# Splitting of the pointwise-conv weight units into high and low parts: moved from GpSimd to ScalarE and VectorE inside the conv loops

A Trainium2 kernel in raw Bass, reviewed for correctness before it was run.

## The reference

~~~python
import math
import jax, jax.numpy as jnp
from jax import lax
import numpy as np
D_MODEL = 1024
BATCH = 1
SEQ = 1024
DEPTH = 2
DEC_BATCH = 8
DEC_SEQ = 4
PAST_LEN = 256
PAGE_SIZE = 128
N_A_LAYERS = DEPTH // 2
N_B_LAYERS = DEPTH - N_A_LAYERS
N_HEADS = 16
HEAD_DIM = D_MODEL // N_HEADS
CONV_WIDTH = 31
D_FF = 256 * math.ceil(8 * D_MODEL / (3 * 256))
Q_BLOCK = 128
LOGIT_BIAS_INIT = -6.0
RMS_EPS = 1e-6
LN_EPS = 1e-5
kernel_name = 'yoco_conformer_conv_stick_breaking_step'
def rms_norm(x, g):
    xf = x.astype(jnp.float32)
    y = xf * lax.rsqrt(jnp.mean(xf * xf, axis=-1, keepdims=True) + RMS_EPS)
    return (y * g.astype(jnp.float32)).astype(x.dtype)
def layer_norm(x, g, b):
    xf = x.astype(jnp.float32)
    mu = jnp.mean(xf, axis=-1, keepdims=True)
    xc = xf - mu
    y = xc * lax.rsqrt(jnp.mean(xc * xc, axis=-1, keepdims=True) + LN_EPS)
    return (y * g.astype(jnp.float32) + b.astype(jnp.float32)).astype(x.dtype)
def swiglu(h, w_gate, w_up, w_down):
    return (jax.nn.silu(h @ w_gate) * (h @ w_up)) @ w_down
def conformer_conv(h, buf, w_pw1, b_pw1, w_dw, b_dw, ln_g, ln_b, w_pw2, b_pw2):
    a = h @ w_pw1 + b_pw1
    d = a.shape[-1] // 2
    u = a[..., :d] * jax.nn.sigmoid(a[..., d:])
    full = jnp.concatenate([buf.astype(u.dtype), u], axis=1)
    new_buf = full[:, full.shape[1] - (CONV_WIDTH - 1):]
    c = lax.conv_general_dilated(
        full, w_dw[:, None, :].astype(u.dtype), window_strides=(1,), padding='VALID',
        dimension_numbers=('NWC', 'WIO', 'NWC'), feature_group_count=d) + b_dw
    c = jax.nn.silu(layer_norm(c, ln_g, ln_b))
    return c @ w_pw2 + b_pw2, new_buf
def stick_breaking_weights(z, mask):
    log_beta = jax.nn.log_sigmoid(z)
    log_1m = jnp.where(mask, jax.nn.log_sigmoid(-z), 0.0)
    ax = z.ndim - 1
    tail = lax.cumsum(log_1m, axis=ax, reverse=True) - log_1m
    return jnp.where(mask, jnp.exp(log_beta + tail), 0.0)
def stick_breaking_prompt(q, k, v, bias):
    b, t, h, dh = q.shape
    nb = t // Q_BLOCK
    scale = 1.0 / math.sqrt(dh)
    q_blocks = q.reshape(b, nb, Q_BLOCK, h, dh).transpose(1, 0, 2, 3, 4)
    kpos = jnp.arange(t)
    bias_f = bias.astype(jnp.float32)[None, :, None, None]
    def block(args):
        q_blk, start = args
        z = jnp.einsum('bqhd,bkhd->bhqk', q_blk, k,
                       preferred_element_type=jnp.float32) * scale + bias_f
        qpos = start + jnp.arange(Q_BLOCK)
        mask = kpos[None, :] < qpos[:, None]
        a = stick_breaking_weights(z, mask)
        return jnp.einsum('bhqk,bkhd->bqhd', a, v.astype(jnp.float32)).astype(q.dtype)
    out = lax.map(block, (q_blocks, jnp.arange(nb) * Q_BLOCK))
    return out.transpose(1, 0, 2, 3, 4).reshape(b, t, h, dh)
def stick_breaking_sample(q, k_new, v_new, k_past, v_past, bias):
    p = k_past.shape[1]
    tn = q.shape[1]
    scale = 1.0 / math.sqrt(q.shape[-1])
    z = jnp.concatenate([
        jnp.einsum('bqhd,bkhd->bhqk', q, k_past, preferred_element_type=jnp.float32),
        jnp.einsum('bqhd,bkhd->bhqk', q, k_new, preferred_element_type=jnp.float32)],
        axis=-1) * scale + bias.astype(jnp.float32)[None, :, None, None]
    kpos = jnp.arange(p + tn)
    qpos = p + jnp.arange(tn)
    mask = kpos[None, :] < qpos[:, None]
    a = stick_breaking_weights(z, mask)
    out = (jnp.einsum('bhqk,bkhd->bqhd', a[..., :p], v_past.astype(jnp.float32))
           + jnp.einsum('bhqk,bkhd->bqhd', a[..., p:], v_new.astype(jnp.float32)))
    return out.astype(q.dtype)
def setup_inputs(seed: int = 0) -> dict:
    key = jax.random.key(seed)
    ks = jax.random.split(key, 32)
    f32 = jnp.float32
    n_pages = PAST_LEN // PAGE_SIZE
    n_used = DEC_BATCH * n_pages
    n_phys = n_used + max(1, n_used // 4)
    hd = N_HEADS * HEAD_DIM
    def nrm(k, shape, scale=1.0):
        return jax.random.normal(k, shape, f32) * scale
    page_table = jax.random.permutation(ks[5], n_phys)[:n_used].reshape(DEC_BATCH, n_pages).astype(jnp.int32)
    return {
        'x_prompt': nrm(ks[0], (BATCH, SEQ, D_MODEL)),
        'x_sample': nrm(ks[1], (DEC_BATCH, DEC_SEQ, D_MODEL)),
        'state_conv': nrm(ks[2], (N_A_LAYERS, DEC_BATCH, CONV_WIDTH - 1, D_MODEL), 0.5),
        'cache_k': nrm(ks[3], (n_phys, PAGE_SIZE, N_HEADS, HEAD_DIM)),
        'cache_v': nrm(ks[4], (n_phys, PAGE_SIZE, N_HEADS, HEAD_DIM)),
        'page_table': page_table,
        'norm_mix': 1.0 + nrm(ks[6], (DEPTH, D_MODEL), 0.02),
        'norm_ffn': 1.0 + nrm(ks[7], (DEPTH, D_MODEL), 0.02),
        'conv_w_pw1': nrm(ks[8], (N_A_LAYERS, D_MODEL, 2 * D_MODEL), D_MODEL ** -0.5),
        'conv_b_pw1': nrm(ks[9], (N_A_LAYERS, 2 * D_MODEL), 0.02),
        'conv_w_dw': nrm(ks[10], (N_A_LAYERS, CONV_WIDTH, D_MODEL), CONV_WIDTH ** -0.5),
        'conv_b_dw': nrm(ks[11], (N_A_LAYERS, D_MODEL), 0.02),
        'conv_ln_g': 1.0 + nrm(ks[12], (N_A_LAYERS, D_MODEL), 0.02),
        'conv_ln_b': nrm(ks[13], (N_A_LAYERS, D_MODEL), 0.02),
        'conv_w_pw2': nrm(ks[14], (N_A_LAYERS, D_MODEL, D_MODEL), D_MODEL ** -0.5),
        'conv_b_pw2': nrm(ks[15], (N_A_LAYERS, D_MODEL), 0.02),
        'kv_norm': 1.0 + nrm(ks[16], (D_MODEL,), 0.02),
        'w_kv': nrm(ks[17], (D_MODEL, 2 * hd), D_MODEL ** -0.5),
        'w_q': nrm(ks[18], (N_B_LAYERS, D_MODEL, hd), 0.5 * D_MODEL ** -0.5),
        'w_o': nrm(ks[19], (N_B_LAYERS, hd, D_MODEL), hd ** -0.5),
        'b_logit': LOGIT_BIAS_INIT + nrm(ks[24], (N_B_LAYERS, N_HEADS), 0.5),
        'ffn_w_gate': nrm(ks[20], (DEPTH, D_MODEL, D_FF), D_MODEL ** -0.5),
        'ffn_w_up': nrm(ks[21], (DEPTH, D_MODEL, D_FF), D_MODEL ** -0.5),
        'ffn_w_down': nrm(ks[22], (DEPTH, D_FF, D_MODEL), D_FF ** -0.5),
        'final_norm': 1.0 + nrm(ks[23], (D_MODEL,), 0.02),
    }
def reference(x_prompt, x_sample, state_conv, cache_k, cache_v, page_table,
              norm_mix, norm_ffn, conv_w_pw1, conv_b_pw1, conv_w_dw, conv_b_dw,
              conv_ln_g, conv_ln_b, conv_w_pw2, conv_b_pw2, kv_norm, w_kv, w_q, w_o,
              b_logit, ffn_w_gate, ffn_w_up, ffn_w_down, final_norm):
    xp, xs = x_prompt, x_sample
    dec_b, n_pages = page_table.shape
    hd = N_HEADS * HEAD_DIM
    k_past = cache_k[page_table].reshape(dec_b, n_pages * PAGE_SIZE, N_HEADS, HEAD_DIM)
    v_past = cache_v[page_table].reshape(dec_b, n_pages * PAGE_SIZE, N_HEADS, HEAD_DIM)
    def shared_kv(x):
        kv = rms_norm(x, kv_norm) @ w_kv
        b, t = x.shape[0], x.shape[1]
        return (kv[..., :hd].reshape(b, t, N_HEADS, HEAD_DIM),
                kv[..., hd:].reshape(b, t, N_HEADS, HEAD_DIM))
    conv_bufs_p, conv_bufs_s = [], []
    k_p = v_p = k_s = v_s = None
    for l in range(DEPTH):
        if l < N_A_LAYERS:
            prm = (conv_w_pw1[l], conv_b_pw1[l], conv_w_dw[l], conv_b_dw[l],
                   conv_ln_g[l], conv_ln_b[l], conv_w_pw2[l], conv_b_pw2[l])
            zero_buf = jnp.zeros((xp.shape[0], CONV_WIDTH - 1, xp.shape[-1]), xp.dtype)
            hp, bp = conformer_conv(rms_norm(xp, norm_mix[l]), zero_buf, *prm)
            hs, bs = conformer_conv(rms_norm(xs, norm_mix[l]), state_conv[l], *prm)
            conv_bufs_p.append(bp)
            conv_bufs_s.append(bs)
        else:
            if l == N_A_LAYERS:
                k_p, v_p = shared_kv(xp)
                k_s, v_s = shared_kv(xs)
            j = l - N_A_LAYERS
            qp = (rms_norm(xp, norm_mix[l]) @ w_q[j]).reshape(xp.shape[0], xp.shape[1], N_HEADS, HEAD_DIM)
            qs = (rms_norm(xs, norm_mix[l]) @ w_q[j]).reshape(xs.shape[0], xs.shape[1], N_HEADS, HEAD_DIM)
            op = stick_breaking_prompt(qp, k_p, v_p, b_logit[j])
            os_ = stick_breaking_sample(qs, k_s, v_s, k_past, v_past, b_logit[j])
            hp = op.reshape(xp.shape[0], xp.shape[1], hd) @ w_o[j]
            hs = os_.reshape(xs.shape[0], xs.shape[1], hd) @ w_o[j]
        xp = xp + hp
        xs = xs + hs
        xp = xp + swiglu(rms_norm(xp, norm_ffn[l]), ffn_w_gate[l], ffn_w_up[l], ffn_w_down[l])
        xs = xs + swiglu(rms_norm(xs, norm_ffn[l]), ffn_w_gate[l], ffn_w_up[l], ffn_w_down[l])
    y_prompt = rms_norm(xp, final_norm)
    y_sample = rms_norm(xs, final_norm)
    state_conv_prompt = jnp.stack(conv_bufs_p, axis=0)
    state_conv_sample = jnp.stack(conv_bufs_s, axis=0)
    return (y_prompt, y_sample, state_conv_prompt, state_conv_sample, k_p, v_p, k_s, v_s)
_drawn_inputs = setup_inputs
def setup_inputs(seed=0):
    import zlib
    import numpy as np
    out = dict(_drawn_inputs(seed))
    spreads = {}
    factors = {'cache_k': 3.433,
     'norm_ffn': 3.001,
     'conv_ln_g': 3.802,
     'conv_ln_b': 4.125,
     'kv_norm': 8.21,
     'w_q': 2.948,
     'final_norm': 8.446,
     'conv_b_pw2': 4.222}
    for name, (base, spread) in spreads.items():
        noise = np.random.default_rng([zlib.crc32(name.encode()), seed]).standard_normal(out[name].shape)
        drawn = base * np.exp(spread * noise) if base else spread * noise
        out[name] = __import__('jax').numpy.asarray(drawn.astype(out[name].dtype))
    for name, factor in factors.items():
        out[name] = (out[name] * factor).astype(out[name].dtype)
    return out
~~~

## The kernel before

This version passed the check below.

Parts that the change does not touch are left out, as marked.

~~~python
from contextlib import ExitStack
import numpy as np
import concourse.bass as bass
from concourse import mybir
F32 = mybir.dt.float32
F32R = mybir.dt.float32r
I32 = mybir.dt.int32
ALU = mybir.AluOpType
ACT = mybir.ActivationFunctionType
ds = bass.ds
P = 128
D = 1024
KC = D // P
SEQ = 1024
NB, NQ = 8, 4
NS = NB * NQ
T = SEQ + NS
NTG = 3
TG = T // NTG
PT2 = SEQ - 2 * TG
FC = 2816 // P
NG = FC // 2
H, DH = 16, 64
W = 31
PAD = W - 1
PE_TAPS = 7
LATE_PE_TAPS = (8, 16)
LOOP_CHUNKS = KC - 2
CONV_OPS = 2 * (W - PE_TAPS)
def pe_taps(c):
    return LATE_PE_TAPS[c - LOOP_CHUNKS] if isinstance(c, int) and c >= LOOP_CHUNKS else PE_TAPS
def conv_ops_before(c):
    late = range(LOOP_CHUNKS, c) if isinstance(c, int) else ()
    return c * CONV_OPS - 2 * sum(pe_taps(i) - PE_TAPS for i in late)
SLOT = PAD + NQ
RMS_EPS, LN_EPS = 1e-6, 1e-5
RAW, RING = 2, 4
QT = 512
CLIP = 30.0
MASKED = -1e30
DEC_SPLIT = 6
NZ = 4
LEAD = 5
AT_TILES = 3
LN_EXP_SET = 6
PARAMS = [("g_mix0", 8), ("g_ffn0", 8), ("g_kv", 8), ("g_mix1", 8), ("g_ffn1", 8), ("g_final", 8),
          ("b_pw1", 16), ("b_dw", 8), ("ln_g", 8), ("ln_b", 8), ("b_pw2", 8), ("w_dw", 8 * W)]
NPAR = sum(n for _, n in PARAMS)
# ... lines 49 to 51 left out
U_K = U_FFN0 + 3 * FC
U_V = U_K + 8
U_Q = U_V + 8
U_O = U_Q + 8
U_O2 = U_O + 8
U_FFN1 = U_O2 + 8
UNITS = U_FFN1 + 3 * FC
UNITS_CONV = U_PW2
UNITS_ATT = U_O + 2
assert UNITS % 4 == 0 and UNITS_CONV % 4 == 0 and UNITS_ATT % 4 == 0 and U_FFN1 % 4 == 2
HEAD_CHUNKS = (
    ((3, 0, 4),), ((0, 0, 1), (2, 0, 3)), ((5, 2, 4),), ((1, 0, 2), (5, 0, 2)), ((4, 1, 4),), ((6, 3, 4),),
    ((4, 0, 1), (6, 0, 3)), ((7, 4, 4),), ((7, 0, 4),))
NCHUNK = len(HEAD_CHUNKS)
NATT = H * NCHUNK
PAIR = 2 * NCHUNK
REST_TILE = {3: 0, 5: 1, 1: 2, 4: 0, 6: 1, 7: 2}
SMALL_REST = {0: 0, 2: P + 1}
REST_FREE = {0: -2, 1: -7, 2: -2, 3: 0, 4: 1, 5: 4, 7: 4}
OUT_CHUNK = {NCHUNK + 3: 0, PAIR - 1: 1}
# ... lines 72 to 89 left out
PAIR_FIRST, FOUR_FIRST = layer_jobs(2), layer_jobs(4)
PAIR_LAST = [(u, tg) for u in range(KC - 2) for tg in range(NTG)] + \
            [(u, tg) for tg in range(NTG) for u in (KC - 2, KC - 1)]
OUT_JOBS = [(u, tg) for u in range(KC) for tg in range(2)] + [(u, 2) for u in range(KC)]
DEC_SCORES = {j: range(2 * j - 2, 2 * j) for j in range(1, 9)}
DEC_VALUES = {j: range(4 * (j - 12), 4 * (j - 12) + 4) for j in range(12, 16)}
DEC_CUM = 11
GROUP_JOBS = [(cc, tg) for cc in range(2) for tg in range(NTG)]
FIRST_GROUP_JOBS = [(cc, tg) for tg in range(NTG) for cc in range(2)]
def tiles_until(jobs, u, tg=NTG - 1):
    return jobs.index((u, tg)) + 1
def wait_alone(eng, semaphore, value):
    eng.wait_ge(semaphore, value)
    eng.sem_inc(PASSED[0], 1)
def wait_count(eng, semaphore, count):
    if count > 0:
        eng.wait_ge(semaphore, count)
PASSED = [None]
def build(nc, x_t, params, wstream, conv_state, cache_kt, cache_v, page_table, bias_row, bias_dec,
          y_t, u_tail, us_tail, k_t, v_nat, k_scr, q_scr):
    ctx = ExitStack()
    def sem(name):
        return ctx.enter_context(nc.semaphore(name))
    def sb(name, shape, dt=F32, stack=None):
        return (stack or ctx).enter_context(nc.sbuf_tensor(name, shape, dt))
# ... lines 115 to 117 left out
    xl = sb("xl", [P, KC, T], F32R)
    w_raw = sb("w_raw", [P, RAW, KC * P])
    wh = sb("wh", [P, RING, KC * P], F32R)
    wl = sb("wl", [P, RING, KC * P], F32R)
    par = sb("par", [P, NPAR])
    eps = sb("eps", [P, 2])
# ... lines 124 to 169 left out
    q_sb = [q0_sb, q1_sb]
    rest_tiles = [ssq[:], xg[:].rearrange("p a t -> p (a t)"), rstd[:]]
    small_rest = sq[:].rearrange("p a t -> p (a t)")
    mask_src = small_rest[:, 2 * TG - P:2 * TG]
    def rest(seg, first, n):
        if seg.qb in SMALL_REST:
            tile, base = small_rest, SMALL_REST[seg.qb]
        else:
            tile, base = rest_tiles[REST_TILE[seg.qb]], SEQ - (seg.qb + 1) * P
        return tile[:, base + first:base + first + n]
    ubs = [ub, ssq]
    diag_memory = (xg[:].rearrange("p a t -> p (a t)"), rstd)
    def diag(k):
        return diag_memory[k // 8][:, k % 8 * P:(k % 8 + 1) * P]
    banks = [ctx.enter_context(nc.psum_tensor(f"bank{i}", [P, 512], F32)) for i in range(8)]
    A, B, DN = banks[0:3], banks[3:6], banks[6:8]
    Z, TB = banks[0:NZ], banks[NZ:6]
    off = {}
    o = 0
    for name, n in PARAMS:
        off[name] = o
        o += n
    def pcol(name, c):
        if isinstance(c, int):
            return par[:, off[name] + c:off[name] + c + 1]
        return par[:, ds(c + off[name], 1)]
    def tgs(tg):
        return slice(tg * TG, (tg + 1) * TG)
    w_in = [sem(f"w_in{i}") for i in range(RAW)]
    w_hi = sem("w_hi")
    w_split = sem("w_split")
    w_done = sem("w_done")
    x_in = [sem(f"x_in{tg}") for tg in range(NTG)]
    par_in = sem("par_in")
    us_in = sem("us_in")
    consts = sem("consts")
    const_steps = sem("const_steps")
    class Norm:
        def __init__(self, name):
            self.sq = sem(name + "_sq")
            self.ssq = sem(name + "_ssq")
            self.ms = sem(name + "_ms")
            self.ln = sem(name + "_ln")
            self.rstd = sem(name + "_rstd")
            self.xg = sem(name + "_xg")
            self.hi = sem(name + "_hi")
            self.ready = sem(name + "_ready")
    n_mix0, n_ffn0, n_kv, n_ffn1, n_fin = (Norm(n) for n in ("mix0", "ffn0", "kv", "ffn1", "fin"))
    class Requant:
        def __init__(self, name):
            self.rstd = None
            self.xg, self.hi, self.ready = sem(name + "_xg"), sem(name + "_hi"), sem(name + "_ready")
    n_mix1 = Requant("mix1")
    class Glu:
        done = sem("glu_done")
        sig = sem("glu_sig")
        out = sem("glu_out")
        diag = sem("conv_diag")
        taps = sem("conv_taps")
        init = sem("conv_init")
        conv = sem("conv_step")
        saved = [sem("conv_saved0"), sem("conv_saved1")]
        dec_saved = sem("conv_dec_saved")
# ... lines 233 to 310 left out
    def _(sp):
        def load_unit(u):
            wait_alone(sp, w_split, u + 1)
            sp.dma_start(w_raw[:, u % RAW], wstream[u]).then_inc(w_in[u % RAW], 16)
        def load_units(first, last):
            with sp.Fori(0, (last - first) // 4) as it:
                for s in range(4):
                    u = it * 4 + (first + s)
                    wait_alone(sp, w_split, u + 1)
                    sp.dma_start(w_raw[:, (first + s) % RAW], wstream[ds(u, 1)].rearrange("a p n -> (a p) n"))\
                      .then_inc(w_in[(first + s) % RAW], 16)
        load_units(0, UNITS_ATT)
        for n in range(2):
# ... lines 324 to 326 left out
        def load_head(it, e):
# ... lines 328 to 330 left out
            for part in range(2):
                for half in range(2):
                    sp.dma_start(q_sb[e][part][DH * half:DH * half + DH, :].bitcast(F32), q_scr[h, part])\
                      .then_inc(Att.q_in[e], 16)
            wait_count(sp, Att.av, used)
# ... lines 336 to 365 left out
        for n in range(4):
            load_values(n)
        unit = UNITS_ATT + 2
        for j, (u, tg) in enumerate(OUT_JOBS):
            if tg != 1 and unit < min(U_O + u + 5 + (8 if tg == 2 else 0), U_FFN1 + 2):
                load_unit(unit)
                unit += 1
            for n in DEC_SCORES.get(j, ()):
                if n + 4 < 2 * NB:
                    load_keys(n + 4)
            for n in DEC_VALUES.get(j, ()):
                if n + 4 < 2 * NB:
                    load_values(n + 4)
        while unit < U_FFN1 + 2:
            load_unit(unit)
            unit += 1
        load_units(U_FFN1 + 2, UNITS)
    @block.gpsimd
    def _(pool):
        pool.sem_inc(w_split, RAW)
        pool.memset(eps[:, 0:1], RMS_EPS).then_inc(consts, 1)
        pool.memset(eps[:, 1:2], LN_EPS).then_inc(consts, 1)
        pool.memset(mean_w[:], 1.0 / D).then_inc(consts, 1)
        pool.memset(neg_one[:], -1.0).then_inc(consts, 1)
        pool.memset(ident[:], 0.0).then_inc(const_steps, 1)
        pool.memset(neg_tri[:], -1.0).then_inc(const_steps, 1)
        pool.wait_ge(const_steps, 2)
        pool.affine_select(out=ident[:], in_=ident[:], compare_op=ALU.not_equal, fill=1.0, base=0,
                           pattern=[[-1, P]], channel_multiplier=1).then_inc(consts, 1)
        pool.affine_select(out=neg_tri[:], in_=neg_tri[:], compare_op=ALU.is_ge, fill=0.0, base=0,
                           pattern=[[-1, P]], channel_multiplier=1).then_inc(consts, 1)
        pool.memset(ub[:, 0:PAD], 0.0).then_inc(consts, 1)
        def split_unit(u):
            wait_alone(pool, w_in[u % RAW], (u // RAW + 1) * 16)
            wait_alone(pool, w_done, u + 2)
            pool.tensor_copy(wh[:, u % RING], w_raw[:, u % RAW]).then_inc(w_hi, 1)
            pool.wait_ge(w_hi, u + 1)
            pool.tensor_tensor(wl[:, u % RING], w_raw[:, u % RAW], wh[:, u % RING].bitcast(F32), ALU.subtract)\
                .then_inc(w_split, 1)
        def split_units(first, last):
            with pool.Fori(0, (last - first) // 4) as it:
                for s in range(4):
                    u = it * 4 + (first + s)
                    q, r = divmod(first + s, RAW)
                    pool.wait_ge(w_in[r], (it * (4 // RAW) + (q + 1)) * 16)
                    wait_alone(pool, w_done, u + 2)
                    slot = (first + s) % RING
                    pool.tensor_copy(wh[:, slot], w_raw[:, r]).then_inc(w_hi, 1)
                    pool.wait_ge(w_hi, u + 1)
                    pool.tensor_tensor(wl[:, slot], w_raw[:, r], wh[:, slot].bitcast(F32), ALU.subtract)\
                        .then_inc(w_split, 1)
        split_units(0, UNITS_CONV)
        pool.wait_ge(us_in, 16)
        w_all = par[:, off["w_dw"]:off["w_dw"] + KC * W].rearrange("p (c k) -> p c k", k=W)
        taps = q_dec[:].rearrange("p c b q -> p (c b q)").rearrange("p (n c b q) -> p n c b q", n=2, c=KC, b=NB)
        def decode_conv(part, chunks):
            count = part * 2 * W
            shape = [P, chunks.stop - chunks.start, NB, NQ]
            acc = cv[:, chunks, SEQ:T].rearrange("p c (b q) -> p c b q", q=NQ)
            def per_chunk(cols):
                return cols.unsqueeze(2).unsqueeze(3).to_broadcast(shape)
            bias = per_chunk(par[:, off["b_dw"] + chunks.start:off["b_dw"] + chunks.stop])
            pool.wait_ge(Glu.out, 3 + NTG * chunks.stop)
            for k in range(W):
                tap = taps[:, k % 2, chunks]
                if k >= 2:
                    pool.wait_ge(Glu.dec, count + 2 * k - 2)
                pool.tensor_tensor(tap, us[:, chunks, :, k:k + NQ], per_chunk(w_all[:, chunks, k]), ALU.mult)\
                    .then_inc(Glu.dec, 1)
                pool.wait_ge(Glu.dec, count + 2 * k + 1)
                pool.tensor_tensor(acc, tap, bias if k == 0 else acc, ALU.add).then_inc(Glu.dec, 1)
        decode_conv(0, slice(0, DEC_SPLIT))
        decode_conv(1, slice(DEC_SPLIT, KC))
        pool.wait_ge(Glu.dec, 4 * W)
        pool.memset(q_dec[:], 0.0).then_inc(q_zero, 1)
        split_units(UNITS_CONV, UNITS_ATT)
        pool.wait_ge(n_kv.ready, NTG * KC)
        pool.memset(mask_src, MASKED).then_inc(Att.mask_src, 1)
        pool.wait_ge(Att.mask_src, 1)
        pool.affine_select(out=mask_src, in_=mask_src, compare_op=ALU.is_ge, fill=0.0, base=0,
                           pattern=[[1, P]], channel_multiplier=-1).then_inc(Att.mask_src, 1)
        for n in range(2):
# ... lines 448 to 479 left out
        for u in range(U_O + 7, U_FFN1 + 2):
            split_unit(u)
        split_units(U_FFN1 + 2, UNITS)
    @block.scalar
    def _(act):
# ... lines 485 to 490 left out
        act.dma_start(us[:], conv_state).then_inc(us_in, 16)
        act.sem_inc(Glu.saved[0], 16)
        act.sem_inc(Glu.saved[1], 16)
        act.sem_inc(Ffn.hi, 2)
        def square(n, j, tile):
            act.wait_ge(n.ssq, j + 1)
            act.activation(sq[:, j % 2], tile, ACT.Square).then_inc(n.sq, 1)
        def inv_rms(n, tg, bank):
            if tg:
                act.wait_ge(n.rstd, tg)
            act.wait_ge(n.ms, tg + 1)
            act.activation(lnv[:], bank[:, 0:TG], ACT.Ln, bias=eps[:, 0:1]).then_inc(n.ln, 1)
            act.wait_ge(n.ln, tg + 1)
            act.activation(rstd[:, tgs(tg)], lnv[:], ACT.Exp, scale=-0.5).then_inc(n.rstd, 1)
        def split_norm(n, tg):
            for c in range(KC):
                j = tg * KC + c
                act.wait_ge(n.xg, j + 1)
                act.activation(xh[:, c, tgs(tg)], xg[:, j % 3], ACT.Copy).then_inc(n.hi, 1)
        def norm(n, bank_of):
            table(LN_EXP_SET)
            for tg in range(NTG):
                inv_rms(n, tg, bank_of(tg))
                split_norm(n, tg)
        act.wait_ge(consts, 7)
        act.activation(ident_r[:], ident[:], ACT.Copy).then_inc(consts, 1)
        for tg in range(NTG):
            act.wait_ge(x_in[tg], 16)
            for c in range(KC):
                square(n_mix0, tg * KC + c, x[:, c, tgs(tg)])
        norm(n_mix0, lambda tg: A[tg])
        act.wait_ge(par_in, 16)
        act.wait_ge(n_mix0.ready, NTG * KC)
        def conv_chunk(it, u):
            c = it * 2 + u
            taps = pe_taps(c)
            wait_alone(act, Glu.taps, c + 1)
            for k in range(taps):
                mm = act.activation(diag(k), ident[:], ACT.Copy, scale=pcol("w_dw", c * W + (W - taps + k)))
            mm.then_inc(Glu.diag, 1)
            for tg in range(NTG):
                j = it * (2 * NTG) + (u * NTG + tg)
                act.wait_ge(Glu.done, j + 1)
                wait_alone(act, Glu.out, j + 3)
                act.activation(sq[:, tg % 2], B[tg][:, 0:TG], ACT.Sigmoid, bias=pcol("b_pw1", c + KC))\
                   .then_inc(Glu.sig, 1)
            wait_alone(act, Glu.out, it * (2 * NTG) + (u * NTG + 3 + NTG))
            act.dma_start(u_tail[ds(c, 1)].rearrange("a p n -> (a p) n"), ubs[u][:, SEQ:SEQ + PAD])\
               .then_inc(Glu.saved[u], 16)
            wait_alone(act, Glu.taps, c + 2)
            for h in range(2):
                ins = act.activation(cv[:, ds(c, 1), h * QT:(h + 1) * QT].rearrange("p a t -> p (a t)"), DN[h][:],
                                     ACT.Identity, bias=pcol("b_dw", c))
            ins.then_inc(Glu.init, 1)
        with act.Fori(0, LOOP_CHUNKS // 2) as it:
            conv_chunk(it, 0)
            conv_chunk(it, 1)
        conv_chunk(LOOP_CHUNKS // 2, 0)
        conv_chunk(LOOP_CHUNKS // 2, 1)
        act.dma_start(us_tail, us[:]).then_inc(Glu.dec_saved, 16)
        def ln_squares(tg):
            for c in range(KC):
                j = tg * KC + c
                act.wait_ge(Glu.cen, j + 1)
                act.wait_ge(Glu.sqr, j + 1)
                act.activation(sq[:, j % 2], cv[:, c, tgs(tg)], ACT.Square).then_inc(Glu.sq, 1)
        def ln_tail(tg):
            table(LN_EXP_SET)
            act.wait_ge(Glu.sqr, 2 + (tg + 1) * KC)
            if tg:
                act.wait_ge(Glu.rstd, tg)
            act.activation(lnv[:], DN[tg % 2][:, 0:TG], ACT.Ln, bias=eps[:, 1:2]).then_inc(Glu.ln, 1)
            act.wait_ge(Glu.ln, tg + 1)
            act.activation(rstd[:, tgs(tg)], lnv[:], ACT.Exp, scale=-0.5).then_inc(Glu.rstd, 1)
            for c in range(KC):
                j = tg * KC + c
                act.wait_ge(Glu.y, j + 1)
                if j >= 3:
                    act.wait_ge(Glu.ready, j - 2)
                act.activation(xg[:, j % 3], cv[:, c, tgs(tg)], ACT.Silu, bias=pcol("ln_b", c),
                               scale=pcol("ln_g", c)).then_inc(Glu.act, 1)
                act.wait_ge(Glu.act, j + 1)
                act.activation(xh[:, c, tgs(tg)], xg[:, j % 3], ACT.Copy).then_inc(Glu.hi, 1)
        ln_squares(0)
        ln_squares(1)
        ln_tail(0)
        ln_squares(2)
        ln_tail(1)
        ln_tail(2)
# ... lines 580 to 585 left out
        def ffn(f, n_next):
            def tile(it, jj, cc, parity, tg):
# ... lines 588 to 591 left out
                act.wait_ge(f.mul, j + 4)
                act.activation(hh[:, 2 * parity + cc, tgs(tg)], B[jj % 3][:, 0:TG], ACT.Copy).then_inc(f.hi, 1)
            def group(it, parity, jobs=GROUP_JOBS):
                for jj, (cc, tg) in enumerate(jobs):
# ... lines 596 to 612 left out
        def project_out(l, out, scr, stored, scale):
# ... lines 614 to 624 left out
            for j, (c, tg) in enumerate(PAIR_FIRST):
                if c >= 2 and tg == 0:
                    act.wait_ge(stored[c % 2], per_chunk * (c // 2))
                    if out is None:
                        act.wait_ge(q_bd, 2 * (c - 1))
                n = TG if tg < NTG - 1 else PT2
                act.wait_ge(l.done, l.base + j + 1)
                act.activation(stage[:, c % 2, tgs(tg)], banks[j % 6][:, 0:TG], ACT.Copy, scale=scale)
                act.activation(stage_h[:, c % 2, tg * TG:tg * TG + n], banks[j % 6][:, 0:n], ACT.Copy, scale=scale)\
                   .then_inc(l.out, 1)
                if c and tg == NTG - 1:
                    store(c - 1)
            store(KC - 1)
# ... lines 638 to 648 left out
        for j, (c, tg) in enumerate(PAIR_LAST):
            if tg == 0 and c < 2:
                act.wait_ge(k_stored[c], 5 * 16 * (KC // 2))
            elif tg == 0:
                act.wait_ge(v_turn, 3 * (c - 1))
            act.wait_ge(l_v.done, l_v.base + j + 1)
            act.activation(stage[:, c % 2, tgs(tg)], banks[j % 6][:, 0:TG], ACT.Copy).then_inc(l_v.out, 1)
            if tg == NTG - 1 and 0 < c < KC - 1:
                store_values(c - 1)
        for tg in range(NTG):
# ... lines 659 to 670 left out
        def att_evict(g):
            act.wait_ge(Att.turn, g + 1)
            wait_count(act, Att.av, g + 1 - AT_TILES)
            act.activation(at_sb[:, g % AT_TILES], TB[g % 2][:], ACT.Copy).then_inc(Att.at[0], 1)
        def att_out(g):
            it, qt = g // PAIR, OUT_CHUNK[g % PAIR]
            act.wait_ge(Att.av, g + 1)
            act.activation(xh[:, it, qt * QT:(qt + 1) * QT], DN[qt][:], ACT.Copy).then_inc(Att.o_hi, 1)
        act.wait_ge(Att.const, 2)
        for slot in range(-LEAD, NATT):
            if 0 <= slot + 1 < NATT and (slot + 1) % 2 == 0:
                att_evict(slot + 1)
            if slot + LEAD < NATT:
                att_sigmoids(slot + LEAD)
            if slot >= 0 and slot % PAIR in OUT_CHUNK:
                att_out(slot)
        table(LN_EXP_SET)
        def dec_softplus():
# ... lines 689 to 697 left out
        def dec_out():
            act.wait_ge(Dec.pv, 4 + 2 * NB + KC)
            for e in range(2):
                rows = slice(DH * e, DH * e + DH)
                act.activation(xh[rows, :, SEQ:T].rearrange("p c (b q) -> p c b q", q=NQ),
                               DN[0][rows, :].rearrange("p (c b e q) -> p c b e q", c=KC, b=NB, e=2)[:, :, :, e],
                               ACT.Copy).then_inc(Dec.o_hi, 1)
        for j, (u, tg) in enumerate(OUT_JOBS):
            act.wait_ge(l_o.out, l_o.base + j + 7)
# ... lines 707 to 728 left out
    def _(v):
        v.sem_inc(Glu.out, 3)
        v.sem_inc(Glu.conv, 2 * CONV_OPS)
        v.sem_inc(Lin.out, 6)
        v.sem_inc(v_copy, 2)
        v.sem_inc(Ffn.mul, 3)
        v.sem_inc(Ffn.add, 2)
        v.sem_inc(Ffn.lo, 3)
        def clear_ssq(n):
            v.memset(ssq[:], 0.0).then_inc(n.ssq, 2)
# ... lines 739 to 742 left out
        def normalise(n, g_name, tg):
            if n.rstd is not None:
                v.wait_ge(n.rstd, tg + 1)
            for c in range(KC + 1):
# ... lines 747 to 752 left out
                if c:
                    v.wait_ge(n.hi, j)
                    v.tensor_tensor(xl[:, c - 1, tgs(tg)], xg[:, (j - 1) % 3],
                                    xh[:, c - 1, tgs(tg)].bitcast(F32), ALU.subtract).then_inc(n.ready, 1)
        clear_ssq(n_mix0)
        for tg in range(NTG):
            for c in range(KC):
                add_square(n_mix0, tg, tg * KC + c)
        v.wait_ge(par_in, 16)
        for tg in range(NTG):
            normalise(n_mix0, "g_mix0", tg)
        v.wait_ge(us_in, 16)
        v.wait_ge(consts, 7)
        v.memset(ssq[:, 0:PAD], 0.0).then_inc(ub_pad, 1)
        v.wait_ge(ub_pad, 1)
        def glu_rows(half, u):
            c = half * 2 + u
            for tg in range(NTG):
                v.wait_ge(Glu.sig, c * NTG + (tg + 1))
                if tg == 0:
                    v.wait_ge(Glu.saved[u], half * 16 + 16)
                    v.wait_ge(Glu.conv, c * CONV_OPS + CONV_OPS)
                n = TG if tg < NTG - 1 else PT2
                ins = v.scalar_tensor_tensor(out=ubs[u][:, PAD + tg * TG:PAD + tg * TG + n], in0=A[tg][:, 0:n],
                                             scalar=pcol("b_pw1", c), in1=sq[:, tg % 2, 0:n],
                                             op0=ALU.add, op1=ALU.mult)
                if tg == NTG - 1:
                    row = us[:, c, :, PAD:SLOT] if isinstance(c, int) else \
                        us[:, ds(c, 1), :, PAD:SLOT].rearrange("p a b q -> p (a b) q")
                    ins = v.scalar_tensor_tensor(
                        out=row, in0=A[tg][:, PT2:TG].rearrange("p (b q) -> p b q", q=NQ), scalar=pcol("b_pw1", c),
                        in1=sq[:, tg % 2, PT2:TG].rearrange("p (b q) -> p b q", q=NQ), op0=ALU.add, op1=ALU.mult)
                ins.then_inc(Glu.out, 1)
        def conv(half, u):
            c = half * 2 + u
            v.wait_ge(Glu.init, c + 1)
            done = conv_ops_before(c) + 2 * CONV_OPS
            for k in range(W - pe_taps(c)):
                tap = par[:, off["w_dw"] + c * W + k:off["w_dw"] + c * W + k + 1] if isinstance(c, int) else \
                    par[:, ds(c * W + (off["w_dw"] + k), 1)]
                for h in range(2):
                    out = cv[:, c, h * QT:(h + 1) * QT] if isinstance(c, int) else \
                        cv[:, ds(c, 1), h * QT:(h + 1) * QT].rearrange("p a t -> p (a t)")
                    if k:
                        v.wait_ge(Glu.conv, done + (2 * k + h - 1))
                    v.scalar_tensor_tensor(out=out, in0=ubs[u][:, h * QT + k:h * QT + k + QT], scalar=tap, in1=out,
                                           op0=ALU.mult, op1=ALU.add).then_inc(Glu.conv, 1)
        glu_rows(0, 0)
        with v.Fori(0, KC // 2 - 1) as it:
            glu_rows(it, 1)
            conv(it, 0)
            glu_rows(it + 1, 0)
            conv(it, 1)
        glu_rows(KC // 2 - 1, 1)
        conv(KC // 2 - 1, 0)
        conv(KC // 2 - 1, 1)
        def ln_centre(tg):
            v.wait_ge(Glu.mean, tg + 1)
            for c in range(KC):
                v.tensor_tensor(cv[:, c, tgs(tg)], cv[:, c, tgs(tg)], A[tg][:, 0:TG], ALU.subtract)\
                 .then_inc(Glu.cen, 1)
        def ln_scale(tg):
            v.wait_ge(Glu.rstd, tg + 1)
            for c in range(KC + 1):
                j = tg * KC + c
                if c < KC:
                    v.tensor_tensor(cv[:, c, tgs(tg)], cv[:, c, tgs(tg)], rstd[:, tgs(tg)], ALU.mult)\
                     .then_inc(Glu.y, 1)
                if c:
                    v.wait_ge(Glu.hi, j)
                    v.tensor_tensor(xl[:, c - 1, tgs(tg)], xg[:, (j - 1) % 3],
                                    xh[:, c - 1, tgs(tg)].bitcast(F32), ALU.subtract).then_inc(Glu.ready, 1)
        ln_centre(0)
        ln_centre(1)
        ln_scale(0)
        ln_centre(2)
        ln_scale(1)
        ln_scale(2)
        def residual(l, n, bias):
            clear_ssq(n)
            for j, (u, tg) in enumerate(FOUR_FIRST):
                xt = x[:, u, tgs(tg)]
                v.wait_ge(l.done, l.base + j + 1)
                if bias:
                    v.scalar_tensor_tensor(out=xt, in0=banks[j % 6][:, 0:TG], scalar=pcol(bias, u),
                                           in1=xt, op0=ALU.add, op1=ALU.add).then_inc(l.out, 1)
# ... lines 839 to 847 left out
        def ffn(f, n_next):
            def group(it, parity, jobs=GROUP_JOBS):
                for jj, (cc, tg) in enumerate(jobs):
# ... lines 851 to 854 left out
                    v.wait_ge(f.hi, j + 3)
                    slot = 2 * parity + cc
                    v.tensor_tensor(hl[:, slot, tgs(tg)], hidden, hh[:, slot, tgs(tg)].bitcast(F32),
                                    ALU.subtract).then_inc(f.lo, 1)
            def down(it):
                for c in range(KC):
# ... lines 861 to 884 left out
        def stage_lo(l, c, tg):
            n = TG if tg < NTG - 1 else PT2
            v.wait_ge(l.out, l.base + 6 + tiles_until(PAIR_FIRST, c, tg))
            if c >= 2 and tg == 0:
                v.wait_ge(k_stored[c % 2] if l is l_k else q_stored[c % 2], (5 if l is l_k else 4) * 16 * (c // 2))
            cols = slice(tg * TG, tg * TG + n)
            v.tensor_tensor(stage_l[:, c % 2, cols], stage[:, c % 2, cols], stage_h[:, c % 2, cols].bitcast(F32),
                            ALU.subtract).then_inc(kq_lo, 1)
        for c, tg in PAIR_FIRST:
            stage_lo(l_k, c, tg)
# ... lines 895 to 932 left out
        def att_out(g):
            it, qt = g // PAIR, OUT_CHUNK[g % PAIR]
            cols = slice(qt * QT, (qt + 1) * QT)
            v.wait_ge(Att.o_hi, 2 * it + qt + 1)
            v.tensor_tensor(xl[:, it, cols], DN[qt][:], xh[:, it, cols].bitcast(F32), ALU.subtract)\
             .then_inc(Att.o_lo, 1)
        for n in range(2):
# ... lines 940 to 949 left out
        v.wait_ge(Att.const, 2)
        for slot in range(-LEAD, NATT):
            if 0 <= slot + 1 < NATT and (slot + 1) % 2:
                att_evict(slot + 1)
            if 0 <= slot + LEAD - 1 < NATT:
                att_rest(slot + LEAD - 1)
            if slot >= 0 and slot % PAIR in OUT_CHUNK:
                att_out(slot)
        def dec_max():
            for n, (i, rows) in enumerate(((2, NS), (1, P), (0, P))):
# ... lines 960 to 964 left out
        def dec_out():
            v.wait_ge(Dec.o_hi, 2)
            for e in range(2):
                rows = slice(DH * e, DH * e + DH)
                v.tensor_tensor(xl[rows, :, SEQ:T].rearrange("p c (b q) -> p c b q", q=NQ),
                                DN[0][rows, :].rearrange("p (c b e q) -> p c b e q", c=KC, b=NB, e=2)[:, :, :, e],
                                xh[rows, :, SEQ:T].bitcast(F32).rearrange("p c (b q) -> p c b q", q=NQ),
                                ALU.subtract).then_inc(Dec.o_lo, 1)
        v.wait_ge(Att.a, NATT)
        clear_ssq(n_ffn1)
# ... lines 975 to 993 left out
    def _(pe):
        pe.sem_inc(w_done, RING)
        pe.sem_inc(Glu.sqr, 2)
        pe.sem_inc(Glu.taps, 1)
        pe.sem_inc(Dec.kz, 4)
        pe.sem_inc(Dec.pv, 4)
        pe.sem_inc(Ffn.down, 1)
        def unit_ready(u):
            pe.wait_ge(w_split, u + (1 + RAW))
        def project(slot, tg, bank, done, release, ready=None, between=None):
            out = bank[:, 0:TG]
            first = True
            for k in range(KC):
                if ready is not None:
                    pe.wait_ge(ready[0], ready[1] + k + 1)
                w = slice(k * P, (k + 1) * P)
                for i, (a, b) in enumerate(((wh, xh), (wh, xl), (wl, xh))):
                    mm = pe.matmul(out, a[:, slot, w], b[:, k, tgs(tg)], start=(k == 0 and i == 0),
                                   stop=(k == KC - 1 and i == 2))
                    if first and release:
                        mm.then_inc(w_done, 1)
                    first = False
                if between is not None:
                    between(k)
            if done is not None:
                mm.then_inc(done, 1)
        def mean_square(n, tg, bank, count):
            pe.wait_ge(n.ssq, 2 + count)
            pe.matmul(bank[:, 0:TG], mean_w[:], ssq[:, tgs(tg)], start=True, stop=True).then_inc(n.ms, 1)
        def linear(l, first_unit, jobs, ready, after=None):
            for j, (u, tg) in enumerate(jobs):
# ... lines 1025 to 1027 left out
                release = j == 0 or jobs[j - 1] == (u - 1, NTG - 1)
                new_group = ready is not None and j == jobs.index((0, tg))
                project((first_unit + u) % RING, tg, banks[j % 6], l.done, release, (ready, tg * KC) if new_group else None)
                if after is not None:
                    after(j)
        pe.wait_ge(consts, 7)
        for tg in range(NTG):
            mean_square(n_mix0, tg, A[tg], (tg + 1) * KC)
        def conv_chunk(it, u):
            unit_ready(it * 4 + 2 * u)
            unit_ready(it * 4 + (2 * u + 1))
# ... lines 1039 to 1051 left out
        for it in range(KC // 2):
            conv_chunk(it, 0)
            conv_chunk(it, 1)
        pe.wait_ge(Glu.out, 3 + NTG * KC)
        for c in range(KC):
            pe.wait_ge(Glu.conv, conv_ops_before(c + 1) + 2 * CONV_OPS)
            if c == 0 or c == DEC_SPLIT:
                pe.wait_ge(Glu.dec, 2 * W if c == 0 else 4 * W)
# ... lines 1060 to 1063 left out
        for tg in range(NTG):
            for c in range(KC):
                pe.wait_ge(Glu.sq, tg * KC + c + 1)
                if tg == 2 and c == 0:
                    pe.wait_ge(Glu.ln, 1)
                pe.matmul(DN[tg % 2][:, 0:TG], mean_w[:], sq[:, (tg * KC + c) % 2], start=(c == 0), stop=(c == KC - 1))\
# ... lines 1070 to 1079 left out
        def ffn(f, first_unit, n_in, n_next):
            def gate_up(it, unit, parity, ready):
                jobs = GROUP_JOBS if ready is None else FIRST_GROUP_JOBS
                for jj, (cc, tg) in enumerate(jobs):
                    if tg == 0:
                        unit_ready(unit + 2 * cc)
                        unit_ready(unit + (2 * cc + 1))
                    pe.wait_ge(f.lo, it * 6 + (f.hidden + jj + 1))
                    s = (first_slot[parity] + 2 * cc) % RING
                    before_done = jj == 0 or (cc == 1 and jobs[jj - 1] == (0, NTG - 1))
                    project(s, tg, A[jj % 3], None, before_done, (ready, tg * KC) if cc == 0 and ready else None)
                    project(s + 1, tg, B[jj % 3], f.up, tg == NTG - 1)
            def down_tile(s, parity, c, tg, n, it, release):
                pe.wait_ge(f.add, it * 24 + (f.outs + n + 1))
                first = True
                for kk in range(2):
                    w = slice(((c % 4) * 2 + kk) * P, ((c % 4) * 2 + kk + 1) * P)
                    for i, (a, b) in enumerate(((wh, hh), (wh, hl), (wl, hh))):
                        mm = pe.matmul(DN[n % 2][:, 0:TG], a[:, s + c // 4, w], b[:, 2 * parity + kk, tgs(tg)],
                                       start=first, stop=(kk == 1 and i == 2))
                        if first and release:
                            mm.then_inc(w_done, 1)
                        first = False
                mm.then_inc(f.down, 1)
            def down(it, unit, s, parity):
                pe.wait_ge(f.lo, it * 6 + (f.hidden + 9))
                for c in range(KC):
# ... lines 1107 to 1215 left out
        def dec_cum():
# ... lines 1217 to 1221 left out
            pe.matmul(Z[2][0:NS, :], neg_tri[0:NS, 0:NS], ds_sb[0:NS, 2], start=False, stop=True,
                      skip_group_check=True).then_inc(Dec.cum, 1)
            pe.matmul(Z[1][:, :], neg_one[0:NS, :], ds_sb[0:NS, 2], start=False, stop=True,
                      skip_group_check=True).then_inc(Dec.cum, 1)
            pe.matmul(Z[0][:, :], neg_one[0:NS, :], ds_sb[0:NS, 2], start=False, stop=True,
                      skip_group_check=True).then_inc(Dec.cum, 1)
        def dec_new_values():
            pe.wait_ge(Dec.a_mask, 2 * KC)
            for c in range(KC):
                pe.matmul(DN[0][:, c * 64:(c + 1) * 64], vnew[:, c * P:(c + 1) * P],
                          da_sb[0:NS, 2, c * 64:(c + 1) * 64], start=False, stop=True, skip_group_check=True)                  .then_inc(Dec.pv, 1)
        def dec_values(n, c):
            b, j = divmod(n, 2)
# ... lines 1235 to 1284 left out
def kernel(x_prompt, x_sample, state_conv, cache_k, cache_v, page_table, norm_mix, norm_ffn, conv_w_pw1, conv_b_pw1,
# ... lines 1286 to 1322 left out
    args = [nc.dram_tensor(name, v.shape, mybir.dt.from_np(v.dtype), kind="ExternalInput").ap()
            for name, v in ins.items()]
    args += [nc.dram_tensor(name, shape, F32, kind="ExternalOutput").ap() for name, shape in outs.items()]
    args += [nc.dram_tensor(name, (H, 2, DH, SEQ), F32, kind="Internal").ap() for name in ("k_split", "q_split")]
# ... lines 1327 to 1337 left out
~~~

## The change

GpSimd now splits only the first four weight units. The other twelve units of the first pointwise convolution are split inside the conv loops: ScalarE rounds each raw unit to its high part, and VectorE subtracts to get the low part between conv taps. A new semaphore `w_hi_conv` passes each unit from ScalarE to VectorE, while `w_split`, `w_in` and `w_done` keep their meaning for the loader and TensorE. GpSimd advances `w_hi` by the units it no longer handles and is free for the decode convolution.

~~~diff
--- before.py
+++ after.py
@@ -196,8 +196,9 @@
     def tgs(tg):
         return slice(tg * TG, (tg + 1) * TG)
     w_in = [sem(f"w_in{i}") for i in range(RAW)]
     w_hi = sem("w_hi")
+    w_hi_conv = sem("w_hi_conv")
     w_split = sem("w_split")
     w_done = sem("w_done")
     x_in = [sem(f"x_in{tg}") for tg in range(NTG)]
     par_in = sem("par_in")
@@ -413,9 +414,10 @@
                     pool.tensor_copy(wh[:, slot], w_raw[:, r]).then_inc(w_hi, 1)
                     pool.wait_ge(w_hi, u + 1)
                     pool.tensor_tensor(wl[:, slot], w_raw[:, r], wh[:, slot].bitcast(F32), ALU.subtract)\
                         .then_inc(w_split, 1)
-        split_units(0, UNITS_CONV)
+        split_units(0, RING)
+        pool.sem_inc(w_hi, UNITS_CONV - RING)
         pool.wait_ge(us_in, 16)
         w_all = par[:, off["w_dw"]:off["w_dw"] + KC * W].rearrange("p (c k) -> p c k", k=W)
         taps = q_dec[:].rearrange("p c b q -> p (c b q)").rearrange("p (n c b q) -> p n c b q", n=2, c=KC, b=NB)
         def decode_conv(part, chunks):
@@ -520,9 +522,14 @@
                 square(n_mix0, tg * KC + c, x[:, c, tgs(tg)])
         norm(n_mix0, lambda tg: A[tg])
         act.wait_ge(par_in, 16)
         act.wait_ge(n_mix0.ready, NTG * KC)
-        def conv_chunk(it, u):
+        def split_hi(it, u, i):
+            unit, slot = it * 4 + (2 * u + 4 + i), 2 * u + i
+            wait_alone(act, w_in[i], (it * 2 + (u + 3)) * 16)
+            wait_alone(act, w_done, unit + 2)
+            act.activation(wh[:, slot], w_raw[:, i], ACT.Copy).then_inc(w_hi_conv, 1)
+        def conv_chunk(it, u, split=True):
             c = it * 2 + u
             taps = pe_taps(c)
             wait_alone(act, Glu.taps, c + 1)
             for k in range(taps):
@@ -536,18 +543,22 @@
                    .then_inc(Glu.sig, 1)
             wait_alone(act, Glu.out, it * (2 * NTG) + (u * NTG + 3 + NTG))
             act.dma_start(u_tail[ds(c, 1)].rearrange("a p n -> (a p) n"), ubs[u][:, SEQ:SEQ + PAD])\
                .then_inc(Glu.saved[u], 16)
+            if split:
+                split_hi(it, u, 0)
             wait_alone(act, Glu.taps, c + 2)
             for h in range(2):
                 ins = act.activation(cv[:, ds(c, 1), h * QT:(h + 1) * QT].rearrange("p a t -> p (a t)"), DN[h][:],
                                      ACT.Identity, bias=pcol("b_dw", c))
             ins.then_inc(Glu.init, 1)
+            if split:
+                split_hi(it, u, 1)
         with act.Fori(0, LOOP_CHUNKS // 2) as it:
             conv_chunk(it, 0)
             conv_chunk(it, 1)
-        conv_chunk(LOOP_CHUNKS // 2, 0)
-        conv_chunk(LOOP_CHUNKS // 2, 1)
+        conv_chunk(LOOP_CHUNKS // 2, 0, split=False)
+        conv_chunk(LOOP_CHUNKS // 2, 1, split=False)
         act.dma_start(us_tail, us[:]).then_inc(Glu.dec_saved, 16)
         def ln_squares(tg):
             for c in range(KC):
                 j = tg * KC + c
@@ -782,9 +793,13 @@
                     ins = v.scalar_tensor_tensor(
                         out=row, in0=A[tg][:, PT2:TG].rearrange("p (b q) -> p b q", q=NQ), scalar=pcol("b_pw1", c),
                         in1=sq[:, tg % 2, PT2:TG].rearrange("p (b q) -> p b q", q=NQ), op0=ALU.add, op1=ALU.mult)
                 ins.then_inc(Glu.out, 1)
-        def conv(half, u):
+        def split_lo(half, u, i):
+            unit, slot = half * 4 + (2 * u + 4 + i), 2 * u + i
+            v.wait_ge(w_hi_conv, unit - (RING - 1))
+            v.tensor_tensor(wl[:, slot], w_raw[:, i], wh[:, slot].bitcast(F32), ALU.subtract).then_inc(w_split, 1)
+        def conv(half, u, split=True):
             c = half * 2 + u
             v.wait_ge(Glu.init, c + 1)
             done = conv_ops_before(c) + 2 * CONV_OPS
             for k in range(W - pe_taps(c)):
@@ -796,17 +811,19 @@
                     if k:
                         v.wait_ge(Glu.conv, done + (2 * k + h - 1))
                     v.scalar_tensor_tensor(out=out, in0=ubs[u][:, h * QT + k:h * QT + k + QT], scalar=tap, in1=out,
                                            op0=ALU.mult, op1=ALU.add).then_inc(Glu.conv, 1)
+                if split and k in (6, 14):
+                    split_lo(half, u, k // 14)
         glu_rows(0, 0)
         with v.Fori(0, KC // 2 - 1) as it:
             glu_rows(it, 1)
             conv(it, 0)
             glu_rows(it + 1, 0)
             conv(it, 1)
         glu_rows(KC // 2 - 1, 1)
-        conv(KC // 2 - 1, 0)
-        conv(KC // 2 - 1, 1)
+        conv(KC // 2 - 1, 0, split=False)
+        conv(KC // 2 - 1, 1, split=False)
         def ln_centre(tg):
             v.wait_ge(Glu.mean, tg + 1)
             for c in range(KC):
                 v.tensor_tensor(cv[:, c, tgs(tg)], cv[:, c, tgs(tg)], A[tg][:, 0:TG], ALU.subtract)\
~~~

## The check

The check is the build for the chip, then a run in the instruction-level simulator with its race detector on. The run must end, and the outputs must be finite and agree with the reference within bounds. The ways it can end:

A. it passes
B. a data race: two accesses to the same memory (SBUF, PSUM or DRAM) that nothing orders, a PSUM bank conflict among them
C. a semaphore race: a wait that different increments can meet, or an increment or clear that is not ordered with a wait and can change what the wait sees
D. deadlock or hang: instructions wait on each other for ever, whether the build finds the cycle, the simulator stops, or the run times out
E. NaN or inf turns up in an output or on the way
F. wrong values: finite, but they differ from the reference by more than the check allows
G. a read of memory that was never written or still holds another tile's data, or an access out of bounds
H. the build refuses the kernel: no space, an operand or instruction that the hardware rules do not allow, or a check of the builder such as low-precision accumulation
I. the chip stops the program with an error

## The review, before the run

Write c for the chunk, `it * 2 + u`. Chunk c uses units 2c and 2c+1.

**Coverage.** ScalarE and VectorE each loop over c = 0..5 and handle units 2c+4 and 2c+5, which are units 4..15. GpSimd does 0..3 and resumes at `UNITS_CONV`, which is 16. In the loop `pe_taps` is 7, so k runs to 23 and both 6 and 14 occur; `k // 14` gives 0 and 1. The last two chunks pass `split=False` on both engines.

**Counts.**
- `w_in[i]`: unit 2c+4+i is load number c+3 of its raw slot, and the wait is `(it * 2 + (u + 3)) * 16`. Right.
- `w_done`: `unit + 2` is GpSimd's old formula. Unit 4 waits for 6 (unit 0 finished) and unit 5 for 7 (first matmul of chunk 1).
- `w_hi_conv`: `unit - (RING - 1)` is 1 for unit 4 and 12 for unit 15.
- `w_hi`: 4 + 12 = 16, so unit 16's wait for 17 needs its own copy. GpSimd waited for 4 before the `sem_inc`.

**Two engines incrementing `w_split` (least trusted).** GpSimd brings it to 2 + 4 = 6. VectorE's first increment is in conv(0), after `glu_rows(it, 1)`. That needs TensorE's chunk 1, which passed `unit_ready(3)`, a wait for 6, so unit 4 cannot stand in for unit 3. At the other end, GpSimd reaches unit 16 only after `Glu.out` of 27. That needs chunk 7, which waits for 18, so unit 15's increment is already in. The increments are totally ordered.

**Deadlock.** VectorE's order is glu_rows(c), conv(c-1), glu_rows(c+1), conv(c).
- ScalarE's first split in chunk c needs unit 2c+4 loaded, hence `w_split` at 2c+5. For c = 0 GpSimd supplies it; otherwise conv(c-1) does at k = 6. The sigmoids of chunk c are already issued, so VectorE can reach that point.
- ScalarE's second split needs `w_done` at 2c+7, the first matmul of chunk c+1. TensorE needs `w_split` at 2c+6, which conv(c-1) supplies at k = 14. conv(c-1) needs only `Glu.init` and high parts from ScalarE's chunk c-1. `Glu.init` for chunk c is issued before this wait.
- VectorE's wait at k = 14 in conv(c) needs chunk c+1 started on TensorE; glu_rows(c+1) has already consumed that chunk.

No cycle appears. TensorE's conv body is partly hidden, but either plausible place for the tap matmuls gives the same result.

**Buffers.**
- `wh` slot: ScalarE waits `w_done`, which follows TensorE's last read.
- `wl` slot: VectorE waits `w_hi_conv`, which carries the `w_done` ordering with it.
- `w_raw`: the next load waits for VectorE's `w_split`, and VectorE waited for ScalarE's read. Only one load per `w_in` semaphore is in flight, which matters because, as the Trainium skill's "DMA: Bandwidth & Descriptors" states, partial completions of DMAs sharing a semaphore can mix.
- TensorE's `unit_ready` covers both writes through the same chain.

**Decode convolution starting earlier.** It still waits for `Glu.out` at 21 or 27, which orders `us`, and `par` through VectorE's `par_in` wait. The `us` and `cv` regions it touches stay disjoint from those VectorE writes at the same time. `q_dec` could alias something in the hidden allocation lines, but the new start point is nearly the old one.

**Operands and numerics.** `ACT.Copy` into F32R followed by a VectorE subtract is already used for `xh` and `xl`. All operands start at partition 0. Subtracting a constant from a loop expression already occurs in `conv_ops_before`. One more semaphore is the only added resource.

**Same-engine order on VectorE.** The inserted subtract does not touch `cv` or increment `Glu.conv`, so the tap chain's counts still hold.

A 87%, B 3%, C 3%, D 3%, E 0.5%, F 1%, G 0.5%, H 2%, I 0%.

Forecast: A

## The result

The version passed the check. It also gave the right result on a Trainium2 chip.

## An earlier try

An earlier version of this change failed with a semaphore race:

~~~text
SemaphoreRace: Activation (I-2113) increments semaphore 103:w_hi from 4 to 5 and is not ordered after Pool (I-857)'s wait for it >= 4, which can be met by Pool (I-855) (incremented it to 4) and also by this update: on hardware the wait may pass after either.
~~~

From that version to this one:

~~~diff
--- before.py
+++ after.py
@@ -191,18 +191,19 @@
         o += n
     def pcol(name, c):
         if isinstance(c, int):
             return par[:, off[name] + c:off[name] + c + 1]
         return par[:, ds(c + off[name], 1)]
     def tgs(tg):
         return slice(tg * TG, (tg + 1) * TG)
     w_in = [sem(f"w_in{i}") for i in range(RAW)]
     w_hi = sem("w_hi")
+    w_hi_conv = sem("w_hi_conv")
     w_split = sem("w_split")
     w_done = sem("w_done")
     x_in = [sem(f"x_in{tg}") for tg in range(NTG)]
     par_in = sem("par_in")
     us_in = sem("us_in")
     consts = sem("consts")
     const_steps = sem("const_steps")
     class Norm:
         def __init__(self, name):
@@ -409,18 +410,19 @@
                     q, r = divmod(first + s, RAW)
                     pool.wait_ge(w_in[r], (it * (4 // RAW) + (q + 1)) * 16)
                     wait_alone(pool, w_done, u + 2)
                     slot = (first + s) % RING
                     pool.tensor_copy(wh[:, slot], w_raw[:, r]).then_inc(w_hi, 1)
                     pool.wait_ge(w_hi, u + 1)
                     pool.tensor_tensor(wl[:, slot], w_raw[:, r], wh[:, slot].bitcast(F32), ALU.subtract)\
                         .then_inc(w_split, 1)
         split_units(0, RING)
+        pool.sem_inc(w_hi, UNITS_CONV - RING)
         pool.wait_ge(us_in, 16)
         w_all = par[:, off["w_dw"]:off["w_dw"] + KC * W].rearrange("p (c k) -> p c k", k=W)
         taps = q_dec[:].rearrange("p c b q -> p (c b q)").rearrange("p (n c b q) -> p n c b q", n=2, c=KC, b=NB)
         def decode_conv(part, chunks):
             count = part * 2 * W
             shape = [P, chunks.stop - chunks.start, NB, NQ]
             acc = cv[:, chunks, SEQ:T].rearrange("p c (b q) -> p c b q", q=NQ)
             def per_chunk(cols):
                 return cols.unsqueeze(2).unsqueeze(3).to_broadcast(shape)
@@ -519,19 +521,19 @@
             for c in range(KC):
                 square(n_mix0, tg * KC + c, x[:, c, tgs(tg)])
         norm(n_mix0, lambda tg: A[tg])
         act.wait_ge(par_in, 16)
         act.wait_ge(n_mix0.ready, NTG * KC)
         def split_hi(it, u, i):
             unit, slot = it * 4 + (2 * u + 4 + i), 2 * u + i
             wait_alone(act, w_in[i], (it * 2 + (u + 3)) * 16)
             wait_alone(act, w_done, unit + 2)
-            act.activation(wh[:, slot], w_raw[:, i], ACT.Copy).then_inc(w_hi, 1)
+            act.activation(wh[:, slot], w_raw[:, i], ACT.Copy).then_inc(w_hi_conv, 1)
         def conv_chunk(it, u, split=True):
             c = it * 2 + u
             taps = pe_taps(c)
             wait_alone(act, Glu.taps, c + 1)
             for k in range(taps):
                 mm = act.activation(diag(k), ident[:], ACT.Copy, scale=pcol("w_dw", c * W + (W - taps + k)))
             mm.then_inc(Glu.diag, 1)
             for tg in range(NTG):
                 j = it * (2 * NTG) + (u * NTG + tg)
@@ -788,19 +790,19 @@
                 if tg == NTG - 1:
                     row = us[:, c, :, PAD:SLOT] if isinstance(c, int) else \
                         us[:, ds(c, 1), :, PAD:SLOT].rearrange("p a b q -> p (a b) q")
                     ins = v.scalar_tensor_tensor(
                         out=row, in0=A[tg][:, PT2:TG].rearrange("p (b q) -> p b q", q=NQ), scalar=pcol("b_pw1", c),
                         in1=sq[:, tg % 2, PT2:TG].rearrange("p (b q) -> p b q", q=NQ), op0=ALU.add, op1=ALU.mult)
                 ins.then_inc(Glu.out, 1)
         def split_lo(half, u, i):
             unit, slot = half * 4 + (2 * u + 4 + i), 2 * u + i
-            v.wait_ge(w_hi, unit + 1)
+            v.wait_ge(w_hi_conv, unit - (RING - 1))
             v.tensor_tensor(wl[:, slot], w_raw[:, i], wh[:, slot].bitcast(F32), ALU.subtract).then_inc(w_split, 1)
         def conv(half, u, split=True):
             c = half * 2 + u
             v.wait_ge(Glu.init, c + 1)
             done = conv_ops_before(c) + 2 * CONV_OPS
             for k in range(W - pe_taps(c)):
                 tap = par[:, off["w_dw"] + c * W + k:off["w_dw"] + c * W + k + 1] if isinstance(c, int) else \
                     par[:, ds(c * W + (off["w_dw"] + k), 1)]
                 for h in range(2):
~~~

## Why

The first pointwise convolution has sixteen units: GpSimd splits 0 to 3, ScalarE and VectorE split 4 to 15. `UNITS_CONV` is `U_PW2`, whose value stands in lines left out; sixteen follows from TensorE's waits, which end at unit 15 in its conv loop.

**`w_hi` and `w_hi_conv`.** The earlier try decides this one. There ScalarE incremented `w_hi`, and the tool named its step "from 4 to 5" as "not ordered after" Pool's wait for 4.

The printed lines show why. ScalarE's split of unit 4 needs load 3 of raw slot 0, which SP issues after `w_split` reaches 5, so GpSimd has finished units 0 to 2. The `w_done` wait for 6 adds that TensorE has finished unit 0 and begun unit 1. Neither covers unit 3, whose subtract waits for `w_hi >= 4`. A rounding of unit 4 could stand in for that of unit 3, and the subtract could read `wh` too early.

Now only ScalarE increments `w_hi_conv`, and only VectorE waits on it: `unit - (RING - 1)` runs from 1 to 12 against twelve increments.

**The catch-up of `w_hi`.** `pool.sem_inc(w_hi, UNITS_CONV - RING)` takes 4 to 16, so unit 16's wait for 17 needs its own copy. The increment follows GpSimd's wait for 4 in its own stream. Without it that wait would never pass; with `UNITS_CONV` as the amount, later waits would pass before their copies. Both are not run.

**`w_split`, still incremented by two engines.** GpSimd brings it to 2 + 4 = 6. VectorE's first increment lies in conv(0), after the GLU of chunk 1. That needs TensorE past `unit_ready(3)`, a wait for 6. At the end, GpSimd returns to splitting after `decode_conv(1, ...)` has waited for `Glu.out` at 27. That implies TensorE passed `unit_ready(15)`, a wait for 18, so VectorE's twelve are all in.

SP's wait for 6 is not shown to come before VectorE's first increment. The increment that reaches 6 is always GpSimd's, though, and the detector accepted it.

**No cycle.** VectorE runs the GLU of chunk c+1 before conv(c). That GLU needs units up to 2c+3. Those were split by k = 14 of conv(c-1), which comes earlier in VectorE's stream, or by GpSimd for c = 0. The wait at k = 14 of conv(c) needs chunk c+1 begun on TensorE, and VectorE has already consumed that chunk. Had conv(c) split units 2c+2 and 2c+3 instead, VectorE would have waited in the GLU of chunk c+1 for its own later subtract. Not run.

**Buffers.** A `w_raw` slot is reloaded after `w_split` counts VectorE's subtract, and that subtract waited for ScalarE's read. A `wh` slot is rewritten after the `w_done` wait; the `wl` write follows through `w_hi_conv`.

**The last two chunks.** `split=False` on both engines keeps units 16 to 19 with GpSimd. If it were dropped, GpSimd's own loop would still hold those units, and ScalarE's rounding of unit 19 would wait for `w_done` at 21, the start of unit 16, ahead of the layer norm whose output unit 16's matmuls read. Not run.

**What stays open.** The detector's exact rule is not shown. TensorE's conv body and the allocation lines are left out, so where the tap matmuls stand and what `q_dec` might share rest on the passing run.

## On a chip

The result states that this version also gave the right result on a Trainium2 chip. How many runs that was is not shown, and a right answer at one timing would not by itself rule out a race; freedom from races rests on the simulator's detector and on the ordering in the code. Whether moving the splits saves time is not shown.

## The review in hindsight

The forecast was right. The deciding step was to treat the two engines that increment `w_split` as the riskiest place and find an ordering at both handovers: "a wait for 6, so unit 4 cannot stand in for unit 3". That is the very test the earlier try failed on `w_hi`. The review also noted that "GpSimd waited for 4 before the `sem_inc`", which is why the catch-up cannot meet an earlier wait.

The `w_split` argument names TensorE's wait for 6 but not SP's waits for 5 and 6, which are met by the same increments. The wait for 5 precedes the load of unit 4 and so VectorE's first increment. The wait for 6 is safe because GpSimd's fourth increment always comes before VectorE's first. The conclusion does not change.

The review left a possible aliasing of `q_dec` open, which was fair, as the allocation lines are left out.

## What to carry to other kernels

When work moves from one engine to another, list every semaphore the two engines now both increment. For each, ask whether the new engine's first increment can come before the old engine's last one, or while a wait for the old engine's increments, on any engine, is still open. If nothing orders them, as with `w_hi` in the earlier try, give the new stage its own semaphore and advance the old count after the waits for its earlier values. If a shared count stays, as `w_split` did, find the wait that orders the increments at each handover.
